# A change to a kernel

A Trainium2 kernel in raw Bass. Each change is traced through the code before it is run; then its result is given, and at the end why.

## The inputs

From the reference program:

~~~python
D_MODEL = 1024
BATCH = 1
SEQ = 512
DEPTH = 1
CHUNK = 64
A_HEADS = 8
A_HEAD_DIM = 64
A_WIDTH = A_HEADS * A_HEAD_DIM
A_LEFT_CHUNKS = 8
A_BAND = (A_LEFT_CHUNKS + 1) * CHUNK
REL_CLIP = 128
B_BLOCK = 128
B_GROUPS = 4
B_WIDTH = D_MODEL // 2
B_GROUP_DIM = B_WIDTH // B_GROUPS
C_WIDTH = D_MODEL // 2
C_BLOCKS = 8
C_BLOCK_DIM = C_WIDTH // C_BLOCKS
CONV_WIDTH = 4
LRU_C = 8.0
N_BRANCH = 3
IN_COLS = 3 * A_WIDTH + 2 * B_WIDTH + 2 * C_WIDTH + N_BRANCH * D_MODEL
N_GROUPS = 4
EXPERTS_PER_GROUP = 4
N_EXPERTS = N_GROUPS * EXPERTS_PER_GROUP
TOP_K = 2
D_EXPERT = D_MODEL // 2
EPS = 1e-6
kernel_name = 'hybrid_streaming_gated_trunk'
~~~

The reference program's inputs, by name, type and shape:

~~~text
x: float32 [1, 512, 1024]
norm1_g: float32 [1, 1024]
w_in: float32 [1, 1024, 6656]
b_gate: float32 [1, 3, 1024]
rel_bias: float32 [1, 8, 257]
sgu_norm_g: float32 [1, 512]
sgu_w: float32 [1, 4, 128, 128]
sgu_b: float32 [1, 4, 128]
conv_w: float32 [1, 4, 512]
conv_b: float32 [1, 512]
rg_wa: float32 [1, 8, 64, 64]
rg_ba: float32 [1, 512]
rg_wx: float32 [1, 8, 64, 64]
rg_bx: float32 [1, 512]
rg_lambda: float32 [1, 512]
w_branch: float32 [1, 3, 512, 1024]
w_out: float32 [1, 1024, 1024]
norm2_g: float32 [1, 1024]
router_grp_w: float32 [1, 1024, 4]
router_grp_b: float32 [1, 4]
router_exp_w: float32 [1, 1024, 16]
router_exp_b: float32 [1, 16]
exp_w_gate: float32 [1, 16, 1024, 512]
exp_w_up: float32 [1, 16, 1024, 512]
exp_w_down: float32 [1, 16, 512, 1024]
final_norm_g: float32 [1024]
~~~

## The kernel

This version passes the check below. Parts that the changes do not touch are left out, as marked.

~~~python
from collections import namedtuple
from contextlib import ExitStack
import concourse.bass as bass
from concourse import mybir
F32 = mybir.dt.float32
F32R = mybir.dt.float32r
BF16 = mybir.dt.bfloat16
I32 = mybir.dt.int32
ALU = mybir.AluOpType
ACT = mybir.ActivationFunctionType
AX = mybir.AxisListType
P = 128
TOK = 512
NT = TOK // P
D = 1024
# ... lines 16 to 18 left out
DH = AW // HEADS
CHUNK = 64
NPAIR = AW // P
# ... lines 22 to 24 left out
NG = 4
EPG = 4
NE = NG * EPG
# ... lines 28 to 34 left out
PER_PAIR = 5
# ... lines 36 to 42 left out
PER_TILE = 12
PAIRED = 14
XR, KK, QQ, UU, XG = range(PER_PAIR)
BRANCH_ORDER = (2, 1, 0)
GROUPS = (((0, 3),), ((1, 3),), ((0, 1), (1, 1)), ((0, 2), (0, 0)), ((1, 2), (1, 0)))
TOGETHER = ((0, 1), (2,), (3, 4))
PER_ATT = len(GROUPS)
# ... lines 50 to 52 left out
    at, out = 0, []
# ... lines 54 to 60 left out
MAX_TILES = NE + OVER
PER_EXPERT = TOK // P
SLOT_TILES = NE * PER_EXPERT
# ... lines 64 to 66 left out
LAST_BLOCKS = (((1, "g", 0, 0), (1, "g", 2, 0))
               + tuple((0, "d", 2 * (r % 2), 512 * (r // 2)) for r in range(4))
               + ((1, "g", 4, 0), (1, "g", 6, 0))
               + tuple((1, "u", 4 * (r % 2), 256 * (r // 2)) for r in range(4))
# ... lines 71 to 78 stand in the diff
    w_out = a["w_out"][0]
    w_g, w_u, w_d = a["exp_w_gate"][0], a["exp_w_up"][0], a["exp_w_down"][0]
    ctx = ExitStack()
    with ctx:
        def sem(name):
            return ctx.enter_context(nc.semaphore(name))
        def psum(name, shape, dt=F32):
            return ctx.enter_context(nc.psum_tensor(name, shape, dt))
        def sb(stack, name, shape, dt=F32):
            return stack.enter_context(nc.sbuf_tensor(name, shape, dt))
        par = sb(ctx, "par", [P, N_PAR])
        chan = sb(ctx, "chan", [P, 8, NPAIR])
        w_first = sb(ctx, "w_first", [P, 2, NT])
        raw = sb(ctx, "raw", [P, 6, 1024])
# ... lines 93 to 96 left out
        stat = sb(ctx, "stat", [P, 8, NT])
        minus_half = sb(ctx, "minus_half", [P, 1])
        slot_idx = sb(ctx, "slot_idx", [P, 2 * NT], I32)
# ... lines 100 to 106 left out
            x0 = sb(s0, "x0", [P, NT, D])
# ... lines 108 to 134 left out
        with ExitStack() as s2:
            x_rows = sb(s2, "x_rows", [P, NT, D])
# ... lines 137 to 141 left out
            xn2 = sb(s2, "xn2", [P, NT, D])
            g2_rows = sb(s2, "g2_rows", [P, D])
            gf_rows = sb(s2, "gf_rows", [P, D])
            xn2T = sb(s2, "xn2T", [P, 2, D])
            quarters = xn2T[:, :, :].rearrange("p a (b n) -> p (a b) n", n=512)
            route = sb(s2, "route", [P, 26, NT * NE])
# ... lines 148 to 151 left out
            block_table = sb(s2, "block_table", [P, 32], I32)
# ... lines 153 to 157 left out
            silu = sb(s2, "silu", [P, DE])
            hid = sb(s2, "hid", [P, DE])
# ... lines 160 to 171 stand in the diff
            return x[:, k:k + PLACED[g], :].rearrange("p k n -> p (k n)")
        with ExitStack() as s3:
            sb(s3, "pad_a3", [P, AREA_A])
            raw_mg = sb(s3, "raw_mg", [P, 8, 1024])
# ... lines 176 to 190 left out
            return gate_buf[:, 3, :] if k % 2 == 0 else macc[:, 0, :]
# ... lines 192 to 198 stand in the diff
            "hi_act lo_pool lo_dve w_used taken "
            "ident_done consts_pool consts_dve zero_done zeros_stored "
# ... lines 201 to 205 left out
            "gate_ready wb_taken macc_done mg_hi_done mg_done x_again x2_ps x2_done x2g_done x2_sq x2_stat x2_rstd xn2_done "
            "tile0_where turned_ps turned_done logits_ps picked counts_ps routed "
# ... lines 208 to 219 stand in the diff
        odd_buf = [raw[:, n, :] for n in (5, 0, 1, 2, 3)] + [raw_mg[:, n, :] for n in range(7)]
        EVEN, ODD = (even_buf, even_in), (odd_buf, odd_in)
        def raw_buf(b):
            return raw[:, b % RAW_MIX, :] if b < B_EXP else even_buf[b - B_EXP]
        def landed(eng, b):
            if b < B_EXP:
                eng.wait_ge(raw_in[b % RAW_MIX], 16 * (b // RAW_MIX + 1))
# ... lines 227 to 241 stand in the diff
            (bufs, sems), count = (at.here, at.here_count) if r < PER_TILE else (at.then, at.then_count)
            return bufs[r % PER_TILE], sems[r % PER_TILE], count
# ... lines 244 to 248 left out
        def lo_wait_loop(eng, i, r):
            eng.wait_ge(S["lo_dve"], loop_block(i, r) - (B_EXP - 1 - LO_DVE_0))
# ... lines 251 to 256 left out
        def split_hi_loop(at, r):
            buf, landed_in, count = place(at, r)
# ... lines 259 to 275 left out
        def gate_steps(r):
            first = PER_ATT * (NPAIR - 1)
            return [first + r] if r < 6 else [first + 6, first + 7] if r == 6 else []
        block = ctx.enter_context(nc.Block())
        @block.sync
        def _(sp):
# ... lines 282 to 290 left out
            def tile_source(e, before, r):
                if r < 4:
                    return rows2(w_g[e], 2 * r, 0)
                if r < 8:
# ... lines 295 to 301 stand in the diff
                load(B_SV + kp, rows2(w_in, 2 * kp, SV0), 2)
# ... lines 303 to 325 left out
            for j in range(NPAIR):
                for r, c0 in enumerate((XR0, K0, Q0, U0, XG0)):
# ... lines 328 to 334 stand in the diff
                    sp.dma_start(x_rows[:, :, :], a["x"][0].rearrange("(t p) n -> p t n", p=P))\
# ... lines 336 to 345 left out
            for r in range(8):
                if r == 3:
                    sp.wait_ge(S["w_used"], B_OUT)
# ... lines 349 to 366 stand in the diff
                sp.wait_ge(S["xT_ps"], turned)
                sp.dma_start(dst, slots[bass.ds(block * P, P), :]).then_inc(landed_in, 16)
# ... lines 369 to 373 left out
            def load_tile(i, places, tiles_back, e, before, next_block=None):
                for r in range(PER_TILE):
# ... lines 376 to 380 left out
                    lo_wait_loop(sp, i, r - tiles_back * PER_TILE)
                    load_block(places, r, tile_source(e, before, r))
            sp.sem_inc(S["x_even_in"], 16)
            sp.wait_ge(S["scattered"], 16 * 2 * NT)
            load_rows(PER_EXPERT, x_odd, S["x_odd_in"], 1)
            for r in range(8, PER_TILE):
# ... lines 387 to 393 stand in the diff
                if r < 8:
# ... lines 395 to 401 left out
            n_stop = sp.value_load(tile_table[0:1, 0:1], min_val=NE - PAIRED, max_val=MAX_TILES - PAIRED)
            with sp.Fori(1, n_stop) as n:
                e = sp.value_load(tile_table[0:1, bass.ds(n + PAIRED, 1)], min_val=0, max_val=NE - 1)
                before = sp.value_load(tile_table[0:1, bass.ds(n + (PAIRED - 1), 1)], min_val=0, max_val=NE - 1)
                block = sp.value_load(block_table[0:1, bass.ds(n + (PAIRED + 1), 1)], min_val=0,
                                      max_val=SLOT_TILES - 1)
                load_tile(n + (PAIRED - 1), EVEN, 1, e, before, block)
            last = sp.value_load(tile_table[0:1, bass.ds(n_stop + PAIRED, 1)], min_val=0, max_val=NE - 1)
            before = sp.value_load(tile_table[0:1, bass.ds(n_stop + (PAIRED - 1), 1)], min_val=0, max_val=NE - 1)
            for s, (e, what, k0, c0) in enumerate(LAST_BLOCKS):
                lo_wait_loop(sp, n_stop + (PAIRED - 1), s - PER_TILE)
                expert = (before, last)[e]
                if what == "u":
                    sp.dma_start(even_buf[s % PER_TILE].rearrange("p (k n) -> p k n", k=4),
                                 w_u[expert, k0 * P:(k0 + 4) * P, c0:c0 + 256].rearrange("(k p) n -> p k n", p=P))\
# ... lines 417 to 427 stand in the diff
            pool.memset(minus_half[:, :], -0.5).then_inc(S["consts_pool"], 1)
# ... lines 429 to 431 left out
            pool.wait_ge(S["consts_pool"], 1)
# ... lines 433 to 462 left out
            for r, (base, pattern) in enumerate((
# ... lines 464 to 470 left out
                pool.iota(route[:, 19 + r, 0:n], pattern=pattern, base=base, channel_multiplier=0,
                          allow_small_or_imprecise_dtypes=True)\
                    .then_inc(S["consts_pool"], 1)
            pool.iota(count_row[:, :], pattern=[[1, P]], base=1, channel_multiplier=0,
# ... lines 475 to 485 stand in the diff
            def x2_power(t):
# ... lines 487 to 489 left out
            def scatter(t):
                if t == 0:
                    pool.wait_ge(S["zeros_stored"], 16 * (SLOT_TILES + 1))
                pool.wait_ge(S["xn2_done"], t + 1)
                pool.wait_ge(S["routed"], t + 1)
                for k in range(2):
                    pool.indirect_dma_start(
                        slots, bass.IndirectOffsetOnAxis(ap=slot_idx[:, 2 * t + k:2 * t + k + 1], axis=0),
                        xn2[:, t, :], None).then_inc(S["scattered"], 16)
            x2_power(0)
            for t in range(1, NT):
# ... lines 501 to 513 stand in the diff
                        info, bass.IndirectOffsetOnAxis(ap=info_idx[:, 0, 2 * t + k:2 * t + k + 1], axis=0),
# ... lines 515 to 579 stand in the diff
                   .then_inc(S["x0_sq_done"], 1)
# ... lines 581 to 787 left out
            def silu_part(used):
                act.wait_ge(S["w_used"], used)
                act.activation(silu[:, :], ps[:, 0, :], ACT.Silu).then_inc(S["silu_done"], 1)
            def hT_hi_part(n):
# ... lines 792 to 804 stand in the diff
                act.activation(tile0_part(xT_hi, g), ps[:, 5 + g, 0:P * PLACED[g]], ACT.Copy)\
                   .then_inc(S["xT0_hi_done"], 1)
                if g == 1:
                    act.wait_ge(S["exp_in"], 2)
                    act.activation(route[:, 4, 0:4 * NG], route[:, 3, 0:4 * NG], ACT.Exp)\
                       .then_inc(S["exp_done"], 1)
                    act.activation(route[:, 12, :], route[:, 10, :], ACT.Exp).then_inc(S["exp_done"], 1)
                    act.activation(att[:, 0, 0:1], minus_half[:, :], ACT.Silu)
            act.sem_inc(S["xT_hi_done"], 1)
            for r in range(1, 8):
# ... lines 815 to 818 left out
                else:
                    split_hi_loop(at_odd(0), r + AHEAD - 8)
                if r == 4:
# ... lines 822 to 831 stand in the diff
                    if r == 4:
                        hT_hi_part(i)
                    if r == 6 and block is None:
# ... lines 835 to 847 stand in the diff
            tiles = n_stop + PAIRED
            with act.Fori(2, PAIRED // 2) as q:
# ... lines 850 to 853 left out
            def hT_hi_half(h):
                act.wait_ge(S["hT_ps"], tiles + h)
                act.activation(hT_hi[:, 2 * h:2 * h + 2, :].rearrange("p k n -> p (k n)"), ps[:, 2 + h, 0:2 * P], ACT.Copy)\
                   .then_inc(S["hT_hi_done"], 1)
            at = at_last(n_stop)
            hT_hi_part(at.i)
            for s in range(1, PER_TILE + 1):
# ... lines 861 to 894 stand in the diff
               .then_inc(S["z_norm"], 1)
        @block.tensor
        def _(pe):
# ... lines 898 to 1182 left out
            def tile(at, hi=xT_hi, lo=xT_lo):
                i = at.i
                for r in range(PER_TILE):
                    if r == 0:
                        pe.wait_ge(S["xT_done"], i + 1)
                        pe.wait_ge(S["silu_done"], i)
                    if r == 4:
                        turn_h(i)
                    if r == 8:
                        turn_x(at.x, at.x_in, at.x_count)
                        pe.wait_ge(S["hT_done"], i)
                    lo_wait_loop(pe, i, r)
                    slot = (8 + r) % HI_SLOTS
                    if r < 8:
                        expert_block(slot, r // 4, 2 * (r % 4), KD, hi, lo)
                    else:
                        expert_block(slot, 5 + (r - 8) // 2, 2 * (r % 2), DE // P, hT_hi, hT_lo)
# ... lines 1200 to 1227 left out
            for s, (e, what, k0, c0) in enumerate(LAST_BLOCKS):
# ... lines 1229 to 1234 left out
                else:
# ... lines 1236 to 1242 stand in the diff
                    expert_block(slot, 5 + c0 // 512, k0, DE // P, hT_hi, hT_lo)
# ... lines 1244 to 1248 left out
        def _(dve):
            chained = [0]
            def link(ins):
                chained[0] += 1
                ins.then_inc(S["dve_chain"], 1)
                dve.wait_ge(S["dve_chain"], chained[0])
# ... lines 1255 to 1406 left out
            def c_out(j):
                dve.wait_ge(S["taken"], pair_block(j, XG) + 1)
                dve.tensor_tensor(gx[:, :], gx[:, :], conv[:, :], ALU.mult).then_inc(S["c_mid"], 1)
            def b_out(j):
                dve.wait_ge(S["mix_ps"], j + 1)
                dve.wait_ge(S["u_done"], j + 1)
                link(dve.tensor_tensor(rgate[:, :].rearrange("p (n t) -> p n t", n=NT),
                                       ps[:, 2, :].rearrange("p (n t) -> p n t", n=NT),
                                       sgu_b_sb[:, j, :].unsqueeze(1).to_broadcast([P, NT, P]), ALU.add))
                dve.tensor_tensor(gu[:, :], gu[:, :], rgate[:, :], ALU.mult).then_inc(S["b_mid"], 1)
            def lo_parts(j):
# ... lines 1418 to 1421 left out
                dve.tensor_tensor(br_lo[:, 1, j, :], gu[:, :], br_hi[:, 1, j, :].bitcast(F32), ALU.subtract)\
# ... lines 1423 to 1430 stand in the diff
                    if r == UU and j > 0:
                        if j > 1:
                            a_out_lo(j - 2)
# ... lines 1434 to 1439 stand in the diff
                            convolve(j, step)
# ... lines 1441 to 1468 left out
            def mg_lo_part(k):
                dve.wait_ge(S["mg_hi_done"], k + 1)
                dve.scalar_tensor_tensor(out=mg_lo[:, k, :], in0=macc_of(k), scalar=0.5,
                                         in1=mg_hi[:, k, :].bitcast(F32), op0=ALU.mult, op1=ALU.subtract)\
                   .then_inc(S["mg_done"], 1)
# ... lines 1474 to 1486 stand in the diff
                        for c in range(2):
# ... lines 1488 to 1493 left out
            dve.wait_ge(S["w_used"], B_OUT + 4)
            def row(n, *shape):
                size = 1
                for x in shape:
                    size *= x
                flat = route[:, n:n + 2, :].rearrange("p a b -> p (a b)")[:, 0:size] if size > NT * NE \
                    else route[:, n, 0:size]
                if len(shape) == 2:
                    return flat.rearrange("p (a b) -> p a b", a=shape[0])
                return flat
            def spread(x, *shape):
                return x.unsqueeze(2).to_broadcast([P, *shape])
            def four(n):
                return route[:, 2, NT * n:NT * (n + 1)]
# ... lines 1508 to 1582 left out
            def last_tile_rows():
                for n in range(2):
                    link(dve.tensor_tensor(last_rows[:, n:n + 1], last_rows[:, n:n + 1], last_rows[:, 2:3], ALU.max))
                    dve.tensor_scalar(last_rows[:, n:n + 1], last_rows[:, n:n + 1], float(P), float(n * P),
# ... lines 1587 to 1624 stand in the diff
                              g2_col.unsqueeze(2).to_broadcast([P, KD, NG + NE]), ALU.mult)\
# ... lines 1626 to 1670 left out
            for g in range(3):
# ... lines 1672 to 1674 left out
                dve.tensor_tensor(tile0_part(xT_lo, g), ps[:, 5 + g, 0:P * PLACED[g]],
# ... lines 1676 to 1694 stand in the diff
                    split_lo_loop(at, r + AHEAD)
                    if r == 5:
                        hT_lo_part(i)
                    if r == 8:
                        dve.wait_ge(S["hT_ps"], i)
                        hidden(loop_block(i, 8), i + 1)
                    if r == 9:
                        xT_lo_part(i + 2)
# ... lines 1703 to 1707 left out
# ... lines 1708 to 1718 stand in the diff
            with dve.Fori(1, n_stop) as n:
                tile(at_last(n))
            def hidden_half(h):
                at = slice(256 * h, 256 * (h + 1))
                dve.wait_ge(S["w_used"], loop_block(tiles, 2 * h - 2))
# ... lines 1724 to 1726 left out
                dve.wait_ge(S["hT_hi_done"], tiles + h)
# ... lines 1728 to 1732 left out
            for s in range(PER_TILE + 1):
# ... lines 1734 to 1736 left out
                if s == 9:
                    dve.wait_ge(S["hT_ps"], at.i)
                    dve.wait_ge(S["silu_done"], tiles)
                    hidden_half(0)
# ... lines 1741 to 1755 stand in the diff
                dve.scalar_tensor_tensor(out=z_home[:, at], in0=ps[:, 5 + c, :], scalar=last_info[:, 1:2].bitcast(F32),
                                         in1=z_home[:, at], op0=ALU.mult, op1=ALU.add).then_inc(S["z_sum"], 1)
            def z_weigh(c):
                at = slice(512 * c, 512 * (c + 1))
# ... lines 1760 to 1785 stand in the diff
# ... lines 1786 to 1799 left out
~~~

## The check

Each version is built for the chip and then run in the instruction-level simulator with its race detector on. The run must end, and the outputs must be finite and agree with the reference within bounds. A version can fail by a data race, a semaphore race, a deadlock, NaN or inf, wrong values, a read of memory that it has not written, or a refusal by the build. The simulator fills memory that was never written with NaN and refuses most reads of bytes that still belong to an earlier tile.

## Change 1, to the kernel above

~~~diff
--- before.py
+++ after.py
@@ -71,8 +71,8 @@
                + tuple((1, "d", 2 * (r // 2), 512 * (r % 2)) for r in range(4)))
 def build(nc, a, out):
     slots = nc.dram_tensor("slots", [SLOT_TILES * P, D], F32, kind="Internal").ap()
-    acc = nc.dram_tensor("acc", [TOK + P, D], F32, kind="Internal").ap()
-    info = nc.dram_tensor("info", [P * SLOT_TILES, 2], I32, kind="Internal").ap()
+    last_x = nc.dram_tensor("last_x", [P, D], F32, kind="Internal").ap()
+    info = nc.dram_tensor("info", [P * SLOT_TILES, 4], I32, kind="Internal").ap()
     toep = nc.dram_tensor("toep", [HEADS, 3 * P], F32, kind="Internal").ap()
     w_in = a["w_in"][0]
     w_branch = a["w_branch"][0]
@@ -160,12 +160,12 @@
             y_tile = sb(s2, "y_tile", [P, D])
             raw_c = sb(s2, "raw_c", [P, 4, 1024])
             count_row = sb(s2, "count_row", [P, P])
-            slot_info = sb(s2, "slot_info", [P, SLOT_TILES, 2], I32)
-            pick_info = sb(s2, "pick_info", [P, NT, 2, 2], I32)
+            slot_info = sb(s2, "slot_info", [P, SLOT_TILES, 4], I32)
+            pick_info = sb(s2, "pick_info", [P, NT, 2, 4], I32)
             info_idx = sb(s2, "info_idx", [P, 2, 2 * NT], I32)
-            tokens = sb(s2, "tokens", [P, 1], I32)
             out_rows = sb(s2, "out_rows", [P, NT], I32)
-            last_info = sb(s2, "last_info", [P, 2], I32)
+            last_places = sb(s2, "last_places", [P, NT], I32)
+            last_info = sb(s2, "last_info", [P, 4], I32)
         g2_col = route[:, 24, 40:40 + KD]
         def tile0_part(x, g):
             k = sum(PLACED[:g])
@@ -192,7 +192,7 @@
         def probs_of(n):
             return probs_third[:, :] if n % 3 == 2 else probs[:, n % 3, :]
         info_words = slot_info[:, :, :].rearrange("p b n -> p (b n)")
-        y_home, z_home, y_weighed, z_weighed = xn2[:, 2, :], xn2[:, 3, :], raw_mg[:, 1, :], raw_mg[:, 0, :]
+        y_home, z_home, z_weighed = xn2[:, 2, :], xn2[:, 3, :], raw_mg[:, 0, :]
         ps = psum("ps", [P, 8, 512])
         S = {n: sem(n) for n in (
             "g1_spread ones_done x0_sq_done x0_stat x0_rstd x0_norm x0_turned xn_hi_done xn_done "
@@ -208,12 +208,13 @@
             "xT0_ps xT0_hi_done xT0_done "
             "exp_in exp_done scattered tab "
             "x_even_in x_odd_in xT_ps xT_hi_done xT_done silu_done hid_done hT_ps hT_hi_done hT_done "
-            "acc_in info_filled weighed info_out info_in tokens_in y_act y_added z_in "
-            "y_sq y_stat y_rstd y_weighed y_norm_act y_norm_dve z_sum z_weighed z_norm out_rows_in y_out z_out pool_chain dve_chain").split()}
+            "info_filled info_out info_in y_act y_stored before_last_stored last_x_out z_in early_in "
+            "y_sq y_stat y_rstd y_norm z_sum z_weighed z_norm y_out dve_chain").split()}
         raw_in = [sem(f"raw_in{s}") for s in range(RAW_MIX)]
         even_in = [sem(f"even_in{s}") for s in range(PER_TILE)]
         odd_in = [sem(f"odd_in{s}") for s in range(PER_TILE)]
-        rows_in = [sem(f"rows_in{s}") for s in range(NT)]
+        x0_in = [sem(f"x0_in{s}") for s in range(NT)]
+        rows_in = [sem(f"rows_in{t}") for t in range(NT)]
         even_buf = ([raw_a[:, n, :] for n in range(3)] + [raw_c[:, n, :] for n in range(4)] + [raw[:, 4, :]]
                     + [raw_mg[:, 7, :], macc[:, :, :].rearrange("p a n -> p (a n)")]
                     + [xn2T[:, n, :] for n in range(2)])
@@ -227,15 +228,17 @@
             else:
                 eng.wait_ge(even_in[b - B_EXP], 16)
         x_even, x_odd = (xn2[:, n, :] for n in range(2))
-        At = namedtuple("At", "i here here_count then then_count x x_in x_count")
+        At = namedtuple("At", "i here here_count then then_count x x_in x_count y_count")
         def at_even(q):
-            return At(2 * q, EVEN, 16 * q + 16, ODD, 16 * q + 16, x_odd, S["x_odd_in"], 16 * q + 16)
+            return At(2 * q, EVEN, 16 * q + 16, ODD, 16 * q + 16, x_odd, S["x_odd_in"], 16 * q + 16,
+                      32 * q)
         def at_odd(q):
-            return At(2 * q + 1, ODD, 16 * q + 16, EVEN, 16 * q + 32, x_even, S["x_even_in"], 16 * q + 32)
+            return At(2 * q + 1, ODD, 16 * q + 16, EVEN, 16 * q + 32, x_even, S["x_even_in"], 16 * q + 32,
+                      32 * q + 16)
         def at_last(n):
             count = 16 * (PAIRED // 2)
             return At(n + (PAIRED - 1), EVEN, n * 16 + count, EVEN, n * 16 + (count + 16),
-                      x_even, S["x_even_in"], n * 16 + (count + 16))
+                      x_even, S["x_even_in"], n * 16 + (count + 16), n * 16 + 16 * (PAIRED - 1))
         def loop_block(i, r):
             return i * PER_TILE + (B_EXP + 8 + r - PER_TILE)
         def place(at, r):
@@ -295,7 +298,7 @@
                     return rows2(w_u[e], 2 * (r - 4), 0)
                 return rows2(w_d[before], 2 * (r % 2), 512 * ((r - 8) // 2))
             for t in range(NT):
-                sp.dma_start(x0[:, t, :], a["x"][0, t * P:(t + 1) * P, :]).then_inc(rows_in[t], 16)
+                sp.dma_start(x0[:, t, :], a["x"][0, t * P:(t + 1) * P, :]).then_inc(x0_in[t], 16)
                 if t == 0:
                     load(B_SV, rows2(w_in, 0, SV0), 2)
             for kp in range(1, 4):
@@ -328,7 +331,7 @@
                     load(pair_block(j, r), cols(c0 + j * P), KD)
                 for n in range(j * SLOT_TILES // NPAIR, (j + 1) * SLOT_TILES // NPAIR):
                     sp.dma_start(slots[n * P:(n + 1) * P, :], raw[:, 4, :]).then_inc(S["zeros_stored"], 16)
-            sp.dma_start(acc[TOK:TOK + P, :], raw[:, 4, :]).then_inc(S["zeros_stored"], 16)
+            sp.dma_start(last_x, raw[:, 4, :]).then_inc(S["zeros_stored"], 16)
             for m in range(NPAIR):
                 if m == 2:
                     sp.wait_ge(S["a_ready"], NPAIR)
@@ -349,18 +352,10 @@
                 if r == 7:
                     sp.wait_ge(S["mg_done"], KD)
                 load_block(EVEN, r, tile_source(0, 0, r))
-            def store_x2(half, t0, t1):
-                at = slice(512 * half, 512 * (half + 1))
-                sp.wait_ge(S["x2_done"], NT * half + t1)
-                sp.dma_start(acc[t0 * P:t1 * P, at].rearrange("(t p) n -> p t n", p=P), x_rows[:, t0:t1, at])\
-                  .then_inc(S["acc_in"], 16)
             for r in range(8):
                 if 1 <= r <= RAW_MIX:
                     lo_wait(sp, B_EXP - RAW_MIX + r - 1)
                 if r == RAW_MIX + 1:
-                    store_x2(0, 0, NT)
-                    for t in range(NT - 1):
-                        store_x2(1, t, t + 1)
                     sp.wait_ge(S["w_used"], B_EXP)
                 load_block(ODD, r, tile_source(1, 0, r))
             def load_rows(block, dst, landed_in, turned):
@@ -387,7 +382,6 @@
                 load_block(ODD, r, tile_source(1, 0, r))
                 sp.sem_inc(even_in[r], 16)
             load_rows(2 * PER_EXPERT, x_even, S["x_even_in"], 1)
-            store_x2(1, NT - 1, NT)
             for r in range(PER_TILE):
                 if r == 8:
                     rows_after(2, EVEN)
@@ -417,11 +411,7 @@
                       .then_inc(even_in[s % PER_TILE], 16)
                 else:
                     load_block(EVEN, s % PER_TILE, rows2((w_g if what == "g" else w_d)[expert], k0, c0))
-            sp.wait_ge(S["y_added"], n_stop * 16 + 16 * (PAIRED - 1))
-            for t in range(NT):
-                sp.dma_start(x_rows[:, t, :], acc[t * P:(t + 1) * P, :]).then_inc(rows_in[t], 16)
-            sp.wait_ge(S["y_out"], 16 * NT)
-            sp.wait_ge(S["z_out"], 16)
+            sp.wait_ge(S["y_out"], 16 * (NT + 1))
         @block.gpsimd
         def _(pool):
             pool.memset(ident[:, :], 0.0).then_inc(S["ident_done"], 1)
@@ -475,11 +465,12 @@
                       allow_small_or_imprecise_dtypes=True).then_inc(S["consts_pool"], 1)
             pool.iota(slot_info[:, :, 0], pattern=[[0, SLOT_TILES]], base=TOK, channel_multiplier=1)\
                 .then_inc(S["consts_pool"], 1)
-            pool.memset(slot_info[:, :, 1], 0).then_inc(S["consts_pool"], 1)
+            pool.memset(slot_info[:, :, 1:4], 0).then_inc(S["consts_pool"], 1)
+            pool.memset(pick_info[:, :, :, 3], 0).then_inc(S["consts_pool"], 1)
             for t in range(NT):
                 pool.iota(pick_info[:, t, :, 0], pattern=[[0, 2]], base=t * P, channel_multiplier=1)\
                     .then_inc(S["consts_pool"], 1)
-            pool.wait_ge(S["consts_pool"], 17)
+            pool.wait_ge(S["consts_pool"], 18)
             pool.dma_start(info.rearrange("(p b) n -> p (b n)", p=P), info_words).then_inc(S["info_filled"], 16)
             for b in range(B_OUT + AHEAD + 1, B_EXP):
                 split_lo(pool, b)
@@ -501,13 +492,12 @@
                 x2_power(t)
                 scatter(t - 1)
             scatter(NT - 1)
-            chained = [0]
-            def link(ins):
-                chained[0] += 1
-                ins.then_inc(S["pool_chain"], 1)
-                pool.wait_ge(S["pool_chain"], chained[0])
+            for k in range(2):
+                pool.tensor_copy(pick_info[:, :, k, 2], slot_idx[:, :].rearrange("p (t k) -> p t k", k=2)[:, :, 1 - k])\
+                    .then_inc(S["consts_pool"], 1)
             pool.wait_ge(S["info_filled"], 16)
-            pool.wait_ge(S["weighed"], 2)
+            pool.wait_ge(S["consts_pool"], 20)
+            pool.wait_ge(S["routed"], NT + 1)
             for t in range(NT):
                 for k in range(2):
                     pool.indirect_dma_start(
@@ -515,65 +505,63 @@
                         pick_info[:, t, k, :], None).then_inc(S["info_out"], 16)
             pool.wait_ge(S["info_out"], 16 * 2 * NT)
             pool.dma_start(info_words, info.rearrange("(p b) n -> p (b n)", p=P)).then_inc(S["info_in"], 16)
-            pool.wait_ge(S["info_in"], 16)
-            def add_result(j, block, rows=y_home):
-                if j is not first:
-                    pool.wait_ge(S["y_added"], j * 16)
-                pool.tensor_copy(tokens[:, :], info_words[:, bass.ds(block * 2, 1)]).then_inc(S["tokens_in"], 1)
-                pool.wait_ge(S["acc_in"], 16 * (NT + 1))
-                pool.wait_ge(S["tokens_in"], j + 1)
-                pool.wait_ge(S["y_act"], j + 1)
-                pool.indirect_dma_start(acc, bass.IndirectOffsetOnAxis(ap=tokens[:, 0:1], axis=0), rows, None,
-                                        compute_op=ALU.add).then_inc(S["y_added"], 16)
-            def block_of(i):
-                return pool.value_load(block_table[0:1, bass.ds(i + 1, 1)], min_val=0, max_val=SLOT_TILES - 1)
-            first = 0
-            add_result(first, 0)
-            add_result(1, PER_EXPERT)
+            pool.wait_ge(S["routed"], NT + 2)
+            for t in range(NT):
+                pool.indirect_dma_start(last_x, bass.IndirectOffsetOnAxis(ap=last_places[:, t:t + 1], axis=0),
+                                        x_rows[:, t, :], None, bounds_check=P - 1, oob_is_err=False)\
+                    .then_inc(S["last_x_out"], 16)
+            pool.wait_ge(S["last_x_out"], 16 * NT)
+            pool.wait_ge(S["scattered"], 16 * 2 * NT)
+            pool.dma_start(z_home, last_x).then_inc(S["z_in"], 16)
             pool.wait_ge(S["tab"], 1)
             n_stop = pool.value_load(tile_table[0:1, 0:1], min_val=NE - PAIRED, max_val=MAX_TILES - PAIRED)
-            with pool.Fori(2, n_stop + (PAIRED - 2)) as j:
-                add_result(j, block_of(j))
-            last_block = block_of(n_stop + (PAIRED - 1))
-            add_result(n_stop + (PAIRED - 2), block_of(n_stop + (PAIRED - 2)), y_tile[:, :])
-            pool.wait_ge(S["y_added"], n_stop * 16 + 16 * (PAIRED - 1))
-            link(pool.tensor_copy(last_info[:, :], info_words[:, bass.ds(last_block * 2, 2)]))
-            pool.indirect_dma_start(z_home, None, acc, bass.IndirectOffsetOnAxis(ap=last_info[:, 0:1], axis=0))\
-                .then_inc(S["z_in"], 16)
-            def y_power(t):
-                pool.wait_ge(S["y_stat"], t + 1)
-                pool.tensor_tensor(stat[:, 7, t:t + 1], stat[:, 6, t:t + 1], minus_half[:, :], ALU.pow)\
-                    .then_inc(S["y_rstd"], 1)
+            last_block = pool.value_load(block_table[0:1, bass.ds(n_stop + PAIRED, 1)], min_val=0,
+                                         max_val=SLOT_TILES - 1)
+            def add_picked(rows, idx, landed_in):
+                pool.indirect_dma_start(rows, None, slots, bass.IndirectOffsetOnAxis(ap=idx, axis=0),
+                                        compute_op=ALU.add).then_inc(landed_in, 16)
+            pool.wait_ge(S["hT_hi_done"], n_stop + (PAIRED - 1))
+            pool.wait_ge(S["y_stored"], n_stop * 16 + 16 * (PAIRED - 1))
+            pool.wait_ge(S["info_in"], 16)
+            pool.tensor_copy(last_info[:, :], info_words[:, bass.ds(last_block * 4, 4)])\
+                .then_inc(S["consts_pool"], 1)
+            pool.wait_ge(S["routed"], NT + 3)
+            for t in range(NT):
+                add_picked(x_rows[:, t, :], slot_idx[:, 2 * t:2 * t + 1], S["early_in"])
+            pool.wait_ge(S["z_in"], 16)
+            pool.wait_ge(S["consts_pool"], 21)
+            pool.wait_ge(S["before_last_stored"], 16)
+            add_picked(z_home, last_info[:, 2:3], S["z_in"])
+            pool.wait_ge(S["early_in"], 16 * NT)
+            for t in range(NT):
+                add_picked(x_rows[:, t, :], slot_idx[:, 2 * t + 1:2 * t + 2], rows_in[t])
+            def power(n):
+                at, mean = (stat[:, 7, n:n + 1], stat[:, 6, n:n + 1]) if n < NT else (stat[:, 4, 3:4], stat[:, 4, 2:3])
+                pool.wait_ge(S["y_stat"], n + 1)
+                pool.tensor_tensor(at, mean, minus_half[:, :], ALU.pow).then_inc(S["y_rstd"], 1)
             def rows_out(t):
-                if t == 0:
-                    pool.wait_ge(S["y_norm_act"], 1)
-                else:
-                    pool.wait_ge(S["y_norm_dve"], t)
+                pool.wait_ge(S["y_norm"], t + 1)
                 pool.indirect_dma_start(out[0], bass.IndirectOffsetOnAxis(ap=out_rows[:, t:t + 1], axis=0),
-                                        x_rows[:, t, :] if t else y_weighed, None,
+                                        x_rows[:, t, :], None,
                                         bounds_check=TOK - 1, oob_is_err=False).then_inc(S["y_out"], 16)
-            pool.wait_ge(S["out_rows_in"], 1)
-            pool.wait_ge(rows_in[0], 32)
-            pool.tensor_tensor(y_weighed, x_rows[:, 0, :], gf_rows[:, :], ALU.mult).then_inc(S["y_weighed"], 1)
-            y_power(0)
-            y_power(1)
+            power(0)
+            power(1)
+            power(2)
             rows_out(0)
-            y_power(2)
+            power(3)
             rows_out(1)
-            y_power(3)
+            power(NT)
             rows_out(2)
-            pool.wait_ge(S["y_stat"], NT + 1)
-            pool.tensor_tensor(stat[:, 4, 3:4], stat[:, 4, 2:3], minus_half[:, :], ALU.pow).then_inc(S["y_rstd"], 1)
-            rows_out(3)
             pool.wait_ge(S["z_norm"], 2)
             pool.indirect_dma_start(out[0], bass.IndirectOffsetOnAxis(ap=last_info[:, 0:1], axis=0), z_weighed, None,
-                                    bounds_check=TOK - 1, oob_is_err=False).then_inc(S["z_out"], 16)
+                                    bounds_check=TOK - 1, oob_is_err=False).then_inc(S["y_out"], 16)
+            rows_out(3)
         @block.scalar
         def _(act):
             act.dma_start(g1_row[:, :], a["norm1_g"][0:1, :]).then_inc(S["g1_in"], 16)
             act.dma_start(probs[0:HEADS, 0, 0:2 * CLIP + 1], a["rel_bias"][0]).then_inc(S["relb_in"], 16)
             def x_square(t):
-                act.wait_ge(rows_in[t], 16)
+                act.wait_ge(x0_in[t], 16)
                 if t > 0:
                     act.wait_ge(S["x0_sq_done"], t)
                 act.activation(x0_sq[:, :], x0[:, t, :], ACT.Square, accum_out=stat[:, 0, t:t + 1])\
@@ -792,13 +780,17 @@
                 act.wait_ge(S["hT_ps"], n)
                 act.activation(hT_hi[:, :, :].rearrange("p k n -> p (k n)"), ps[:, 2, :], ACT.Copy)\
                    .then_inc(S["hT_hi_done"], 1)
-            def y_part(used, at, block):
+            def y_part(used, at, block, stored="y_stored"):
                 n = at.i
                 act.wait_ge(S["w_used"], used)
                 act.wait_ge(S["info_in"], 16)
-                act.wait_ge(S["tokens_in"], n)
+                act.wait_ge(S["y_stored"], at.y_count)
                 act.activation(y_home, ps[:, 5:7, :].rearrange("p a n -> p (a n)"), ACT.Copy,
-                               scale=info_words[:, bass.ds(block * 2 + 1, 1)].bitcast(F32)).then_inc(S["y_act"], 1)
+                               scale=info_words[:, bass.ds(block * 4 + 1, 1)].bitcast(F32)).then_inc(S["y_act"], 1)
+                act.wait_ge(S["y_act"], n + 1)
+                act.dma_start(slots[bass.ds(block * P, P), :], y_home).then_inc(S[stored], 16)
+            act.sem_inc(S["y_stored"], 16)
+            act.sem_inc(S["y_act"], 1)
             split_hi(B_EXP + AHEAD)
             for g in range(3):
                 act.wait_ge(S["xT0_ps"], g + 1)
@@ -822,10 +814,13 @@
                     silu_part(B_EXP + 4)
                 if r == 6:
                     xT_hi_part(2, first_hi)
-            def tile(at, block=None, tile_index=None):
+            FIRST, SECOND = 1, 2
+            def tile(at, block=None, tile_index=None, count=None):
                 i = at.i
                 for r in range(PER_TILE):
                     split_hi_loop(at, r + AHEAD + 1)
+                    if r == 2 and count == SECOND:
+                        y_part(loop_block(1, PER_TILE), at_odd(0), 0)
                     if r == 3:
                         act.wait_ge(S["hid_done"], i)
                         silu_part(loop_block(i, 4))
@@ -835,13 +830,14 @@
                         block = block_of(tile_index)
                     if r == 8:
                         xT_hi_part(i + 2)
-                y_part(loop_block(i, PER_TILE), at, block)
+                if count != FIRST:
+                    y_part(loop_block(i, PER_TILE), at, block)
             def block_of(tile_index):
                 return act.value_load(block_table[0:1, bass.ds(tile_index + 1, 1)], min_val=0,
                                       max_val=SLOT_TILES - 1)
             split_hi_loop(at_odd(0), AHEAD)
-            tile(at_odd(0), 0)
-            tile(at_even(1), PER_EXPERT)
+            tile(at_odd(0), 0, count=FIRST)
+            tile(at_even(1), PER_EXPERT, count=SECOND)
             tile(at_odd(1), 2 * PER_EXPERT)
             act.wait_ge(S["tab"], 1)
             n_stop = act.value_load(tile_table[0:1, 0:1], min_val=NE - PAIRED, max_val=MAX_TILES - PAIRED)
@@ -861,34 +857,32 @@
                 split_hi_loop(at, s + AHEAD)
                 if s == 6:
                     before_block = block_of(n_stop + (PAIRED - 2))
-                    act.wait_ge(S["w_used"], loop_block(at.i, 6))
-                    act.activation(y_tile[:, :], ps[:, 5:7, :].rearrange("p a n -> p (a n)"), ACT.Copy,
-                                   scale=info_words[:, bass.ds(before_block * 2 + 1, 1)].bitcast(F32))\
-                       .then_inc(S["y_act"], 1)
+                    y_part(loop_block(at.i, 6), at, before_block, "before_last_stored")
                 if s == 8:
                     act.wait_ge(S["hid_done"], at.i)
                     silu_part(loop_block(at.i, 8))
                 if s == 10:
                     hT_hi_half(0)
+            squares = [0]
+            def square(junk, x, total):
+                if squares[0]:
+                    act.wait_ge(S["y_sq"], squares[0])
+                act.activation(junk, x, ACT.Square, accum_out=total).then_inc(S["y_sq"], 1)
+                squares[0] += 1
             def y_square(t):
-                act.wait_ge(rows_in[t], 32)
-                if t > 0:
-                    act.wait_ge(S["y_sq"], t)
-                act.activation(y_tile[:, :], x_rows[:, t, :], ACT.Square, accum_out=stat[:, 6, t:t + 1])\
-                   .then_inc(S["y_sq"], 1)
+                act.wait_ge(rows_in[t], 16)
+                square(y_tile[:, :], x_rows[:, t, :], stat[:, 6, t:t + 1])
+            def z_square(c):
+                at = slice(512 * c, 512 * (c + 1))
+                act.wait_ge(S["z_sum"], c + 1)
+                square(y_tile[:, at], z_home[:, at], stat[:, 4, c:c + 1])
             hT_hi_half(1)
             y_square(0)
             y_square(1)
-            act.wait_ge(S["y_weighed"], 1)
-            act.wait_ge(S["y_rstd"], 1)
-            act.activation(y_weighed, y_weighed, ACT.Copy, scale=stat[:, 7, 0:1]).then_inc(S["y_norm_act"], 1)
             y_square(2)
+            z_square(0)
             y_square(3)
-            act.wait_ge(S["y_sq"], NT)
-            for c in range(2):
-                act.wait_ge(S["z_sum"], c + 1)
-                act.activation(y_tile[:, 512 * c:512 * (c + 1)], z_home[:, 512 * c:512 * (c + 1)], ACT.Square,
-                               accum_out=stat[:, 4, c:c + 1]).then_inc(S["y_sq"], 1)
+            z_square(1)
             act.wait_ge(S["z_weighed"], 1)
             act.wait_ge(S["y_rstd"], NT + 1)
             act.activation(z_weighed[:, 0:512], z_weighed[:, 0:512], ACT.Copy, scale=stat[:, 4, 3:4])\
@@ -1236,7 +1230,7 @@
                     if s == 2:
                         pe.wait_ge(S["hT_done"], i)
                     if s == PER_TILE:
-                        pe.wait_ge(S["y_act"], i)
+                        pe.wait_ge(S["y_act"], tiles)
                         pe.wait_ge(S["hT_done"], tiles)
                     if s == PER_TILE + 2:
                         pe.wait_ge(S["hT_done"], tiles + 1)
@@ -1423,8 +1417,6 @@
                    .then_inc(S["b_ready"], 1)
             for j in range(NPAIR):
                 for r in range(PER_PAIR):
-                    if r == XR and j > 0:
-                        c_out(j - 1)
                     if r == QQ:
                         for step in range(2, CONV + 1):
                             convolve(j, step)
@@ -1434,6 +1426,7 @@
                     if j > 0:
                         attention(PER_PAIR * (j - 1) + r)
                     if r == XR and j > 0:
+                        c_out(j - 1)
                         b_out(j - 1)
                     if r == KK:
                         for step in range(2):
@@ -1474,13 +1467,13 @@
             for m in range(NPAIR):
                 for r in range(PER_OUT):
                     if m == 0:
-                        if r == 0:
-                            c_out(NPAIR - 1)
-                            b_out(NPAIR - 1)
                         if r in (3, 7):
                             a_out_lo(NPAIR - 2 if r == 3 else NPAIR - 1)
                         for step in gate_steps(r):
                             attention(step)
+                        if r == 0:
+                            c_out(NPAIR - 1)
+                            b_out(NPAIR - 1)
                         if r == 1:
                             lo_parts(NPAIR - 1)
                     if r % 3 == 0 and r > 0:
@@ -1587,38 +1580,65 @@
                                       ALU.mult, ALU.add)
             def info_rows():
                 at = info_idx[:, 0, :]
+                dve.wait_ge(S["routed"], NT)
                 dve.tensor_scalar(at, slot_idx[:, :], P - 1, 6, ALU.bitwise_and, ALU.logical_shift_left)
                 link(dve.tensor_scalar(info_idx[:, 1, :], slot_idx[:, :], 7, None, ALU.logical_shift_right))
                 link(dve.tensor_tensor(at, at, info_idx[:, 1, :], ALU.bitwise_or))
             in_last = route[:, 2, NT * 6:NT * 8].rearrange("p (t k) -> p t k", k=2)
-            def rows_to_store():
-                link(dve.tensor_scalar(in_last, top_slot[:, :, 0:2], last_rows[:, 0:1], None, ALU.is_gt))
-                link(dve.scalar_tensor_tensor(out=in_last, in0=top_slot[:, :, 0:2], scalar=last_rows[:, 1:2], in1=in_last,
+            place_last = route[:, 2, NT * 11:NT * 13].rearrange("p (t k) -> p t k", k=2)
+            def last_rows_out():
+                both = top_slot[:, :, 0:2]
+                link(dve.tensor_scalar(in_last, both, last_rows[:, 0:1], None, ALU.is_gt))
+                link(dve.scalar_tensor_tensor(out=in_last, in0=both, scalar=last_rows[:, 1:2], in1=in_last,
                                               op0=ALU.is_le, op1=ALU.mult))
-                link(dve.tensor_tensor(four(8), in_last[:, :, 0], in_last[:, :, 1], ALU.add))
+                link(dve.scalar_tensor_tensor(out=place_last, in0=both, scalar=last_rows[:, 0:1], in1=in_last,
+                                              op0=ALU.subtract, op1=ALU.mult))
+                link(dve.tensor_reduce(four(8), in_last, AX.X, ALU.add))
+                link(dve.tensor_reduce(four(9), place_last, AX.X, ALU.add))
                 dve.scalar_tensor_tensor(out=out_rows[:, :], in0=four(8), scalar=float(TOK), in1=pick_info[:, :, 0, 0],
-                                         op0=ALU.mult, op1=ALU.add).then_inc(S["out_rows_in"], 1)
+                                         op0=ALU.mult, op1=ALU.add)
+                link(dve.scalar_tensor_tensor(out=four(9), in0=four(8), scalar=-float(P + 1), in1=four(9),
+                                              op0=ALU.mult, op1=ALU.add))
+                dve.tensor_scalar(last_places[:, :], four(9), float(P), None, ALU.add).then_inc(S["routed"], 1)
+            at_first, at_second = top_slot[:, :, 1], top_slot[:, :, 0]
+            swap, apart, before_rows = four(13), four(14), four(15)
+            def gather_order(before):
+                dve.tensor_scalar(before_rows[:, 0:1], block_table[:, bass.ds(before, 1)], float(P), None, ALU.mult)
+                link(dve.tensor_scalar(before_rows[:, 1:2], block_table[:, bass.ds(before, 1)], float(P), float(P),
+                                       ALU.mult, ALU.add))
+                link(dve.tensor_scalar(swap, at_first, before_rows[:, 0:1], None, ALU.is_gt))
+                link(dve.scalar_tensor_tensor(out=swap, in0=at_first, scalar=before_rows[:, 1:2], in1=swap,
+                                              op0=ALU.is_le, op1=ALU.mult))
+                link(dve.tensor_tensor(apart, at_second, at_first, ALU.subtract))
+                link(dve.tensor_tensor(apart, apart, swap, ALU.mult))
+                dve.wait_ge(S["scattered"], 16 * 2 * NT)
+                idx = slot_idx[:, :].rearrange("p (t k) -> p t k", k=2)
+                dve.scalar_tensor_tensor(out=idx[:, :, 0], in0=at_first, scalar=-1.0, in1=apart,
+                                         op0=ALU.add, op1=ALU.add)
+                dve.scalar_tensor_tensor(out=idx[:, :, 1], in0=at_second, scalar=-1.0, in1=apart,
+                                         op0=ALU.add, op1=ALU.subtract).then_inc(S["routed"], 1)
             def shares_in():
                 for n, (x, best, c, at) in enumerate(((logs[:, :, 0:NG], g_max, NG, 3),
                                                       (masked, e_max, NE, 10))):
                     dve.tensor_tensor(row(at, NT, c), x, spread(best, NT, c), ALU.subtract)\
                        .then_inc(S["exp_in"], 1)
-            share, mine = row(12, NT, NE), row(17, NT, NE)
+            share = row(12, NT, NE)
+            mine = route[:, 17:19, :].rearrange("p a b -> p (a b)").rearrange("p (t k e) -> p t k e", t=NT, k=2)
+            w_both = w_first[:, :, :].rearrange("p k t -> p t k")
             total, g_sum = four(3), four(4)
-            def share_of(k):
-                if k == 0:
-                    dve.wait_ge(S["exp_done"], 2)
-                    link(dve.tensor_reduce(g_sum, row(4, NT, NG), AX.X, ALU.add))
-                link(dve.tensor_tensor(mine, where, spread(top_slot[:, :, k], NT, NE), ALU.is_equal))
-                link(dve.tensor_tensor(mine, mine, share, ALU.mult))
-                link(dve.tensor_reduce(w_first[:, k, :], mine, AX.X, ALU.add))
+            def share_of_picks():
+                dve.wait_ge(S["exp_done"], 2)
+                dve.tensor_reduce(g_sum, row(4, NT, NG), AX.X, ALU.add)
+                link(dve.tensor_tensor(mine, where.unsqueeze(2).to_broadcast([P, NT, 2, NE]),
+                                       top_slot[:, :, 0:2].unsqueeze(3).to_broadcast([P, NT, 2, NE]), ALU.is_equal))
+                link(dve.tensor_tensor(mine, mine, share.unsqueeze(2).to_broadcast([P, NT, 2, NE]), ALU.mult))
+                link(dve.tensor_reduce(w_both, mine, AX.X, ALU.add))
             def combine_weights():
-                link(dve.tensor_tensor(total, w_first[:, 0, :], w_first[:, 1, :], ALU.add))
+                link(dve.tensor_reduce(total, w_both, AX.X, ALU.add))
                 link(dve.tensor_tensor(total, total, g_sum, ALU.mult))
                 link(dve.reciprocal(total, total))
-                for k in range(2):
-                    dve.tensor_tensor(pick_info[:, :, k, 1].bitcast(F32), w_first[:, k, :], total, ALU.mult)\
-                       .then_inc(S["weighed"], 1)
+                dve.tensor_tensor(pick_info[:, :, :, 1].bitcast(F32), w_both, spread(total, NT, 2), ALU.mult)\
+                   .then_inc(S["routed"], 1)
             x2_add(0, 0)
             dve.wait_ge(S["route_in"], 48)
             dve.tensor_tensor(router_w[:, :, :], router_w[:, :, :],
@@ -1676,19 +1696,19 @@
                                   tile0_part(xT_hi, g).bitcast(F32), ALU.subtract).then_inc(S["xT0_done"], 1)
                 if g == 0:
                     shares_in()
+                if g == 1:
+                    info_rows()
             dve.sem_inc(S["xT_done"], 1)
             for r in range(3, 8):
                 split_lo(dve, B_EXP + r)
             overflow_count()
-            info_rows()
-            share_of(0)
-            share_of(1)
-            combine_weights()
+            share_of_picks()
             for r in range(AHEAD):
                 split_lo_loop(at_odd(0), r)
                 if r == 0:
                     xT_lo_part(2, first_hi, first_lo)
             hidden(B_EXP + 8, 1)
+            combine_weights()
             def tile(at):
                 i = at.i
                 for r in range(PER_TILE):
@@ -1708,11 +1728,12 @@
             tile(at_odd(1))
             last_tile_rows()
             tile(at_even(2))
-            rows_to_store()
+            last_rows_out()
             tile(at_odd(2))
             dve.wait_ge(S["tab"], 1)
             n_stop = dve.value_load(tile_table[0:1, 0:1], min_val=NE - PAIRED, max_val=MAX_TILES - PAIRED)
             tiles = n_stop + PAIRED
+            gather_order(n_stop + (PAIRED - 1))
             with dve.Fori(3, PAIRED // 2) as q:
                 tile(at_even(q))
                 tile(at_odd(q))
@@ -1741,15 +1762,15 @@
                 if s == 10:
                     hT_lo_half(0)
                     hidden_half(1)
-            def y_mean(t):
-                dve.wait_ge(S["y_sq"], t + 1)
+            def y_mean(t, squared):
+                dve.wait_ge(S["y_sq"], squared)
                 dve.tensor_scalar(stat[:, 6, t:t + 1], stat[:, 6, t:t + 1], 1.0 / D, EPS, ALU.mult, ALU.add)\
                    .then_inc(S["y_stat"], 1)
             def y_normed(t):
                 dve.wait_ge(S["y_rstd"], t + 1)
                 dve.scalar_tensor_tensor(out=x_rows[:, t, :], in0=x_rows[:, t, :], scalar=stat[:, 7, t:t + 1],
                                          in1=gf_rows[:, :], op0=ALU.mult, op1=ALU.mult)\
-                   .then_inc(S["y_norm_dve"], 1)
+                   .then_inc(S["y_norm"], 1)
             def z_sum(c):
                 at = slice(512 * c, 512 * (c + 1))
                 dve.wait_ge(S["w_used"], loop_block(tiles, 3 + c))
@@ -1760,26 +1781,28 @@
                 dve.wait_ge(S["z_sum"], c + 1)
                 dve.tensor_tensor(z_weighed[:, at], z_home[:, at], gf_rows[:, at], ALU.mult)\
                    .then_inc(S["z_weighed"], 1)
-            y_mean(0)
-            y_mean(1)
+            y_mean(0, 1)
+            y_normed(0)
+            y_mean(1, 2)
+            dve.wait_ge(S["consts_pool"], 21)
+            dve.wait_ge(S["z_in"], 32)
+            z_sum(0)
+            z_sum(1)
+            y_mean(2, 3)
             y_normed(1)
-            dve.wait_ge(S["z_in"], 16)
-            z_sum(0)
             z_weigh(0)
-            y_mean(2)
-            y_normed(2)
-            z_sum(1)
+            y_mean(3, 5)
             z_weigh(1)
-            y_mean(3)
-            y_normed(3)
             dve.wait_ge(S["y_sq"], NT + 2)
             link(dve.tensor_tensor(stat[:, 4, 2:3], stat[:, 4, 0:1], stat[:, 4, 1:2], ALU.add))
             dve.tensor_scalar(stat[:, 4, 2:3], stat[:, 4, 2:3], 1.0 / D, EPS, ALU.mult, ALU.add)\
                .then_inc(S["y_stat"], 1)
+            y_normed(2)
             dve.wait_ge(S["y_rstd"], NT + 1)
             dve.wait_ge(S["z_weighed"], 2)
             dve.tensor_scalar(z_weighed[:, 512:], z_weighed[:, 512:], stat[:, 4, 3:4], None, ALU.mult)\
                .then_inc(S["z_norm"], 1)
+            y_normed(3)
 _INS = ("x", "norm1_g", "w_in", "b_gate", "rel_bias", "sgu_norm_g", "sgu_w", "sgu_b", "conv_w", "conv_b",
         "rg_wa", "rg_ba", "rg_wx", "rg_bx", "rg_lambda", "w_branch", "w_out", "norm2_g", "router_grp_w",
         "router_grp_b", "router_exp_w", "router_exp_b", "exp_w_gate", "exp_w_up", "exp_w_down", "final_norm_g")
~~~

### Trace

1. Hunks in order.
- DRAM: `acc` goes, `last_x` [128, 1024] comes; `info` rows grow from 2 to 4 words.
- SBUF: `slot_info`, `pick_info` and `last_info` widen; `tokens` goes; `last_places` comes; `y_weighed` goes.
- Semaphores: `y_stored`, `before_last_stored`, `last_x_out`, `early_in`, `y_norm` come; `x0_in` splits from `rows_in`; `At` gains `y_count`.
- SP: `store_x2` and the reload of `acc` go; zeros go to `last_x`.
- Pool: one more memset (17 to 18), copies of the other slot, `last_x` scatter, `add_picked` gathers, new tail.
- ACT: `y_part` stores its tile into `slots`; the first call moves into tile 2 at r == 2; new squares.
- PE: `y_act` wait becomes `tiles`.
- DVE: `c_out` after `attention`; new `last_rows_out`, `gather_order`, `share_of_picks`; `info_rows` and `combine_weights` move; new tail.

2. `y_stored` counts. ACT starts with `sem_inc(S["y_stored"], 16)`. Tile i waits `y_count` = 16i: at_odd(0) gives 16, at_even(1) 32, at_odd(1) 48, at_last(n) 16(n+13). Before tile i there were i-1 stores, so the value is exactly 16i. Each store is fully awaited before `y_home` is rewritten, so no two DMAs share the count. Pool waits 16(n_stop+13): 16 plus n_stop+12 stores. The store of i = n_stop+13 goes to `before_last_stored`, 16. The counts match.

3. `y_act`: initial 1, then tile i waits i+1 before issuing the DMA, so the copy has landed. PE waits `tiles` = n_stop+14 = 1 + (n_stop+13). This holds.

4. Does PE overwrite banks 5 and 6 before the moved first `y_part` reads them? PE's tile 2 writes them at r = 8, after `hT_done >= 2`. That depends on `hT_hi_part(2)`, which ACT issues at r == 4, after `y_part` at r == 2 and after its `y_act` wait. Ordered.

5. Is `y_home` = `xn2[:, 2, :]` still being scattered when first written? The old `tokens_in` wait is gone. But `w_used >= loop_block(1, 12)` needs tile 1 on PE, whose `x_odd` was loaded after SP's `wait_ge(S["scattered"], 16 * 2 * NT)`. The same chain orders stores into `slots` after the scatters. A block's own input row load precedes its matmuls and so its store.

6. Could `info_in` deadlock? Pool needs `routed >= NT+1`, from `combine_weights`, which DVE issues after `hidden(B_EXP + 8, 1)` and before tile 1. ACT meets its first `info_in` wait only in tile 2. No circle. `routed` then goes NT+2 (`last_rows_out`), NT+3 (`gather_order`), all in DVE order.

7. `info`: address `(slot & 127) << 6 | slot >> 7` indexes rows p*64+b, independent of width. Word 2 is `slot_idx` at 1-k, covered by `consts_pool` 20; word 1 by `routed` NT+1; word 3 by the memset within 18; word 0 by iota. Padding slots keep word 2 = 0, a finite row. `block * 4 + 1` and `last_block * 4` fit the width.

8. `last_places`: for a pick in the last block, place 1..128, minus 129, plus 128 gives 0..127. Otherwise 128, dropped by `bounds_check=P - 1`. Zeros under `last_x` were awaited in `scatter(0)`. `z_home` loads after `last_x_out` 64 and `scattered`, and no printed line writes `xn2[:, 3, :]` in between.

9. `gather_order`: `before` = n_stop+13 indexes tile n_stop+12, the same entry ACT's `before_block` reads. Slot value minus 1 lies in the block when > 128b and <= 128b+128. With swap, idx0 = second-1 and idx1 = first-1. Two picks are in different experts, so idx0 is never in the before-last block. It may be in the last block, where it reads scattered input; that token's `out_rows` is past TOK and dropped. So early gathers and the before-last store touch disjoint rows of `slots`; second gathers wait `before_last_stored`. The source address range is data dependent, so a detector that took all of `slots` would object; by actual bytes there is no overlap.

10. Does rewriting `slot_idx` race with Pool's two copies into `pick_info`? `scattered` does not cover them. But `info_in` follows `consts_pool` 20, ACT waits for it in tile 2, and DVE reaches `gather_order` after tile 5, behind ACT's `hT_hi_done`. Closed through that chain. Whether `block_table` is filled on all 128 partitions is in left-out lines; its [P, 32] shape fits that.

11. Accumulating gathers: the Trainium skill's DMA page ties accumulate to SWDGE, and these are issued from Pool, with fp32 on both sides. The same page warns that an accumulate must wait for an earlier write of the same bytes: early adds are awaited by `early_in` 64 before the second adds, and `z_in` 16 precedes the `z_home` add. `x_rows` reads for `last_x` are awaited before any add.

12. `mine` now covers route rows 17 and 18, 128 columns = 4*2*16. The 4-D views have three free dims. Iota constants begin at row 19. Whether row 18 or columns 44..63 of row 2 are live elsewhere is in left-out lines. `link` separates each dependent step; the unlinked `g_sum` reduce is followed by linked ones.

13. Tail. ACT squares: y0, y1, y2, z0, y3, z1 reach 1..6. DVE asks 1, 2, 3, 5, then 6: right. `y_stat` reaches 1..4, then 5 for z. Pool: powers 0, 1, 2, `rows_out(0)` needs `y_norm` 1; power 3 needs 4; `rows_out(1)` needs 2; power(NT) needs 5. DVE emits `y_normed(1)` before `y_mean(3, 5)`, and z's mean before `y_normed(2)`, so nothing circles. `z_sum` waits `z_in` 32 and `consts_pool` 21. `z_norm` 2 is one from each engine. `y_out` ends at 80, as SP asks.

14. `c_out` after `attention`: `gx` and `conv` are next rewritten from r == KK on, later than the new place. Whether ACT or PE needs `c_mid` before feeding that attention step is in left-out lines; in the `j` loop `b_out` already stood behind the same step. SP's removed `x2_done` waits stood before loads into `raw_mg[:, 0..]`; `w_used >= B_EXP` remains, and the printed x2 data live in `x_rows`.

15. The printed counts, orders and index arithmetic close. The riskiest new access is the early gather from `slots` beside the before-last store, closed by `gather_order` and `routed >= NT+3`. What remains is risk in unprinted lines: the `c_out` order and route row 18. The forecast is a pass.

Verdict before the run: it passes the check (chance of passing: 68 in 100).

### Result

The version passed the check. It also gave the right result on a Trainium2 chip.

## Why change 1 passed

A near version failed with a data race:

~~~text
RaceCondition: Single-core race (core 0)
READ(slot_idx) without proper synchronization with prior op WRITE(slot_idx) which is DVE instruction #384, but this READ is only synchronized with DVE instructions through #383.
Prior Instruction I-6804 : DVE TensorScalarPtr wait:S[dve_chain]>=168 out=[dt.int32@slot_idx_set+6:[[8, 128], [1, 2]]] in=[dt.float32@route_set+880:[[1664, 128], [1, 2]], -1] op0=AluOpType.add reverse0=False op1=AluOpType.bypass reverse1=False apply_transpose=False is_tensor_scalar_addr=False is_scalar_tensor_tensor=False is_tensor_tensor_scan=False negate_second_output=False  update:S[routed]++1
[cut]
~~~

From that version to this one:

~~~diff
--- before.py
+++ after.py
@@ -1581,4 +1581,5 @@
             def info_rows():
                 at = info_idx[:, 0, :]
+                dve.wait_ge(S["routed"], NT)
                 dve.tensor_scalar(at, slot_idx[:, :], P - 1, 6, ALU.bitwise_and, ALU.logical_shift_left)
                 link(dve.tensor_scalar(info_idx[:, 1, :], slot_idx[:, :], 7, None, ALU.logical_shift_right))
~~~

The moved `info_rows()` is the place that could most easily have broken. It now runs at `g == 1` in the tile-0 loop, and its first instruction reads all of `slot_idx`. The near version's message gives the last write as a DVE instruction (#384) into `slot_idx_set+6`, two words. That instruction raises `routed` and not `dve_chain`. Its own wait, `dve_chain>=168`, orders only what came before it. The message says the later read is synchronized only through #383. It does not name the reader. The diff points to `dve.tensor_scalar(at, slot_idx[:, :], ...)`: `dve.wait_ge(S["routed"], NT)` is the only difference, and that line is the first read of `slot_idx` behind it. `routed` reaches NT only when the fourth pair of slots is written, so the wait covers #384.

The deciding rule is in the message and the Trainium skill's VectorE page: queue order, and the DRAIN too, do not make a same-engine read-after-write safe. In the kernel before the change, `info_rows()` stood after `overflow_count()`. A linked instruction there likely covered #384, but its body is left out. That page also measured that one intervening DVE op removes the stale read. `shares_in()` and the subtracts stand between here, so whether the near version gives wrong values on a chip is not shown.

The trace in hindsight. The forecast was right, but the riskiest spot was only partly examined. Step 1 records that `info_rows` moves, yet no step quotes `dve.wait_ge(S["routed"], NT)` or asks what orders its read of `slot_idx`. Of `info_rows`, step 7 checks only the address arithmetic, and step 10 looks only at the later rewrite of `slot_idx`. Steps 2, 3 and 13 recount correctly.

Step 14 is false in "SP's removed x2_done waits stood before loads into `raw_mg[:, 0..]`": the last one, in `store_x2(1, NT - 1, NT)`, stood after the load of `x_even`, before the EVEN loads.

Steps 10, 12 and 14 leaned on left-out lines. The pass settles for the check the doubts about `c_out`, the `route` columns and `block_table`; the correct chip result agrees with it.

To carry over. When a DVE routine moves earlier, find the last writer of each buffer it reads, which semaphore that writer raises, and whether a wait now stands between them; a chained wait covers a producer only if the chain includes it or a later DVE instruction.
